# A change to a kernel

A Trainium2 kernel in raw Bass. Each change is traced through the code before it is run; then its result is given, and at the end why.

## The inputs

From the reference program:

~~~python
D_MODEL = 1024
BATCH = 1
SEQ = 512
DEPTH = 2
DEC_BATCH = 8
DEC_SEQ = 4
PAST_LEN = 2048
PAGE_SIZE = 128
N_GLA = (DEPTH + 1) // 2
N_MLA = DEPTH // 2
ALPHA = (2.0 * DEPTH) ** 0.25
BETA = (8.0 * DEPTH) ** -0.25
LN_EPS = 1e-5
RMS_EPS = 1e-6
NEG_INF = -1e30
GLA_HEADS = 4
GLA_DK = D_MODEL // 2 // GLA_HEADS
GLA_DV = D_MODEL // GLA_HEADS
GLA_GATE_RANK = 16
GLA_TAU = 16.0
GLA_CHUNK = 64
GLA_IN = 2 * GLA_HEADS * GLA_DK + 2 * GLA_HEADS * GLA_DV + GLA_GATE_RANK
MLA_HEADS = D_MODEL // 128
MLA_D_NOPE = 128
MLA_D_ROPE = 64
MLA_D_V = 128
MLA_Q_LORA = 3 * D_MODEL // 4
MLA_KV_LORA = D_MODEL // 4
MLA_IN = MLA_Q_LORA + MLA_KV_LORA + MLA_D_ROPE
ROPE_THETA = 10000.0
Q_BLOCK = 128
PEER_HEADS = 8
PEER_N_KEYS = 128
PEER_N_EXPERTS = PEER_N_KEYS ** 2
PEER_TOPK = 16
PEER_D_QUERY = 256
PEER_BLOCK = 128
kernel_name = 'hybrid_gla_mla_peer_step'
~~~

The reference program's inputs, by name, type and shape:

~~~text
x_prompt: float32 [1, 512, 1024]
x_sample: float32 [8, 4, 1024]
c_prompt: float32 [1, 1024]
c_sample: float32 [8, 1024]
cache_ckv: float32 [1, 160, 128, 256]
cache_krope: float32 [1, 160, 128, 64]
state_gla: float32 [1, 8, 4, 128, 256]
page_table: int32 [8, 16]
ada_w: float32 [2, 1024, 6144]
ada_b: float32 [2, 6144]
ln_g: float32 [2, 2, 1024]
ln_b: float32 [2, 2, 1024]
gla_w_in: float32 [1, 1024, 3088]
gla_w_g2: float32 [1, 16, 512]
gla_b_g: float32 [1, 512]
gla_norm_g: float32 [1, 256]
gla_w_o: float32 [1, 1024, 1024]
mla_w_in: float32 [1, 1024, 1088]
mla_g_q: float32 [1, 768]
mla_g_kv: float32 [1, 256]
mla_w_uq: float32 [1, 768, 1536]
mla_w_uk: float32 [1, 256, 8, 128]
mla_w_uv: float32 [1, 256, 8, 128]
mla_w_o: float32 [1, 1024, 1024]
peer_w_q: float32 [2, 1024, 2048]
peer_k1: float32 [2, 128, 128]
peer_k2: float32 [2, 128, 128]
peer_u: float32 [2, 16384, 1024]
peer_v: float32 [2, 16384, 1024]
~~~

## The kernel

This version passes the check below. Parts that the changes do not touch are left out, as marked.

~~~python
import numpy as np
import concourse.bass as bass
from concourse import mybir
from contextlib import ExitStack
F32 = mybir.dt.float32
F32R = mybir.dt.float32r
I32 = mybir.dt.int32
U32 = mybir.dt.uint32
ALU = mybir.AluOpType
ACT = mybir.ActivationFunctionType
AX = mybir.AxisListType.X
P = 128
D = 1024
KC = D // P
SEQ, DEC_B, DEC_T, PAST, PAGE = 512, 8, 4, 2048, 128
NS_TOK = DEC_B * DEC_T
N = SEQ + NS_TOK
HALF = N // 2
TILES = [(i, P) for i in range(SEQ // P)] + [(SEQ // P, NS_TOK)]
NT = len(TILES)
NSEQ = 1 + DEC_B
ALPHA = 4.0 ** 0.25
LN_EPS, RMS_EPS, NEG = 1e-5, 1e-6, -1e30
GH, GDK, GDV, GCH, GTAU = 4, 128, 256, 64, 16.0
# ... lines 25 to 28 left out
PH, NK, TOPK = 8, 128, 16
TROWS, TCOLS = 4, 4
TCAND = TROWS * TOPK + (TOPK - TROWS) * TCOLS
RING = 8
SLOT = 1024
TPG = 4
NBLK = N // 32
# ... lines 36 to 39 left out
PICK = 3
ND = PICK * P
ROWS = TPG + 1
SPREAD = P // NS_TOK
DBLK = ND // 32
STREAM = 32
HEAD_TURNS, CLOSE_TURNS, IN_BUFS, OUT_BUFS = 70, 20, 2, 3
# ... lines 47 to 49 left out
    at, out = 0, {}
# ... lines 51 to 63 left out
    ps, js = p[:NS_TOK], j[:, :NS_TOK]
# ... lines 65 to 87 left out
        self.eng, self.sem, self.n = eng, sem, 0
# ... lines 89 to 98 left out
        self.sem, self.base = sem, base
# ... lines 100 to 103 left out
        self.buf, self.landed, self.used = buf, landed, used
        self.loaded = self.taken = 0
    def load(self, sp, src):
        n = self.loaded
        if n >= RING:
            sp.wait_ge(self.used, n - RING + 1)
        sp.dma_start(self.buf[:, n % RING, 0:src.shape[-1]], src).then_inc(self.landed[n % RING], 16)
        self.loaded = n + 1
    def load_loop(self, sp, srcs, first, count):
        base = self.loaded
# ... lines 114 to 123 left out
        self.taken = n + 1
        return self.buf[:, n % RING, :]
class Arena:
    def __init__(self, buf, width):
        self.buf, self.width, self.at = buf, width, 0
    def __call__(self, *shape, at=None):
        n = int(np.prod(shape))
        if at is not None:
            self.at = at
        a = self.buf[:, self.at:self.at + n]
        self.at += n
        assert self.at <= self.width, (self.at, self.width)
        if len(shape) == 2:
            a = a.rearrange("p (a b) -> p a b", b=shape[1])
        elif len(shape) == 3:
            a = a.rearrange("p (a b c) -> p a b c", b=shape[1], c=shape[2])
        elif len(shape) == 4:
            a = a.rearrange("p (a b c d) -> p a b c d", b=shape[1], c=shape[2], d=shape[3])
        return a
def cols(tile, np_):
    return slice(tile * P, tile * P + np_)
def build(nc, d):
    ctx = ExitStack()
    with ctx:
        sb = lambda name, w, dt=F32: ctx.enter_context(nc.sbuf_tensor(name, [P, w], dt))
        sem = lambda name: ctx.enter_context(nc.semaphore(name))
# ... lines 150 to 153 left out
        def mark(name, per_use):
            handle, base = shared.get(name, (None, 0))
            handle = handle or sem(name)
            shared[name] = (handle, base + per_use)
            return Mark(handle, base)
        ring_buf = sb("ring", RING * SLOT)[:, :].rearrange("p (s c) -> p s c", c=SLOT)
# ... lines 160 to 162 left out
        modT = sb("modT", 2 * 4 * KC * NSEQ)[:, :].rearrange("p (l w k s) -> p l w k s", l=2, w=4, s=NSEQ)
        lay, ncon = const_layout()
        con = sb("con", ncon)
        arena_w, pick_exp_w = 34360, 11100
# ... lines 167 to 171 left out
        arena_buf = sb("arena", arena_w)
        ps = ctx.enter_context(nc.psum_tensor("ps", [P, 8, 512], F32))
# ... lines 174 to 181 left out
        K = {name: con[:, a:a + n] for name, (a, n) in lay.items()}
        ident = K["ident"]
        ring = Ring(ring_buf, [sem(f"slot{i}_landed") for i in range(RING)], sem("slots_used"))
        used = ring.used
        con_in, x_in, stage_over = sem("con_in"), sem("x_in"), sem("stage_over")
        dve_chain = Steps(nc.vector, sem("dve_step"))
        stages, plan = [], [0]
        def reserve(n):
            plan[0] += n
            return plan[0] - n
        def transpose(pe, out, in_):
            return pe.transpose(out, in_, ident[0:in_.shape[0], 0:in_.shape[0]])
# ... lines 194 to 229 left out
        class RowsOfU:
# ... lines 231 to 274 left out
            def steps(self, e, a, b):
                for n in range(a, b):
                    self.step(e, n)
# ... lines 278 to 282 left out
            def turn(self, e, a, b):
                for n in range(a, b):
                    got, out = self.buffers(n)
                    e.wait_ge(*self.landed[n % IN_BUFS](16 * (n // IN_BUFS + 1)))
                    if n >= OUT_BUFS:
                        self.here(e, n - OUT_BUFS)
                    e.transpose(out.rearrange("p (b k r) -> p k b r", b=4, k=KC),
                                got.rearrange("p (k b r) -> p k b r", b=4, k=KC)).then_inc(self.turned.sem, 1)
# ... lines 291 to 299 left out
            def copy_on_act(self, e, n, h):
# ... lines 301 to 305 left out
                e.activation(o, ps[:, 3 + h, :].rearrange("p (k a r) -> p k a r", k=4, a=4), ACT.Copy).then_inc(self.copied.sem, 1)
        def pair(b):
            return ps[:, b:b + 2, 0:HALF]
        def halves(a):
# ... lines 310 to 315 stand in the diff
                k = CGROUPS * step + j
                mm = pe.matmul(ps[rows_of_cgroup(j), bank, :], cond[:, k], slot_of(k)[:, h * 512:(h + 1) * 512],
                               start=(step == 0), stop=(step == KSTEPS - 1), skip_group_check=True)
                if last_use:
                    mm.then_inc(used, 1)
# ... lines 321 to 331 stand in the diff
            colT_ps, colT_done = mark("u_turn_ps", 1).sem, mark("u_turned", 2).sem
            parts_done, rows_ps = mark("q_var__ada_parts", G6), mark("qT_ps__ada_rows_ps", G6)
# ... lines 334 to 350 left out
            def pe(e):
# ... lines 352 to 360 left out
                for n in range(G6):
# ... lines 362 to 368 left out
                    if n:
                        fold(n - 1)
# ... lines 371 to 377 stand in the diff
                mm.then_inc(colT_ps, 1)
            def dve(e):
                e.memset(cond, 0.0).then_inc(cond_ready, 1)
                e.wait_ge(bias_in, 16)
                def row_out(n):
                    e.wait_ge(*rows_ps(n + 1))
                    o = slice(n * D, (n + 1) * D)
                    b = 4 + 2 * (n % 2)
                    e.tensor_tensor(rows[0:NSEQ, o], ps[0:NSEQ, b:b + 2, :].rearrange("p a b -> p (a b)"),
                                    bias[0:NSEQ, o], ALU.add).then_inc(row_done, 1)
                for n in range(G6):
                    e.wait_ge(used, base + RING * (n + 1))
                    if n >= 2:
                        e.wait_ge(*rows_ps(n - 1))
                    b = 2 * (n % 2)
                    e.tensor_copy(parts[:, n % 2], ps[:, b:b + 2, :].rearrange("p a b -> p (a b)")).then_inc(parts_done.sem, 1)
# ... lines 394 to 407 stand in the diff
            xT_ps, hT_done, tmp_done = mark("xT_ps", KC + 1), mark("hT_done", KC), mark("hT_tmp", 2)
# ... lines 409 to 427 left out
            def dve(e):
# ... lines 429 to 432 left out
                e.wait_ge(*tmp_done(1))
# ... lines 434 to 452 stand in the diff
            def sp(e):
# ... lines 454 to 463 left out
            def pe(e):
                if w_o is not None:
                    for g in range(2):
                        def bank_free(t):
                            if g and t >= 3:
# ... lines 469 to 486 stand in the diff
                    [DEC_B, DEC_T, D])).then_inc(rows_in.sem, 16)
                r = 2 * l + which
                e.dma_start(lng, d["ln_g"][r:r + 1, :].broadcast_to([P, D])).then_inc(rows_in.sem, 16)
# ... lines 490 to 496 left out
            def dve(e):
# ... lines 498 to 513 stand in the diff
                def statistics(t, np_):
                    r, one = slice(0, np_), slice(t, t + 1)
                    for g in range(2):
                        ins = e.bn_stats(st[r, t, g], x[r, t, g * 512:(g + 1) * 512])
                    D_(ins)
                    D_(e.bn_aggr(mv[r, t], st[r, t].rearrange("p a b -> p (a b)")))
                    e.tensor_scalar(rstd[r, one], mv[r, t, 1:2], LN_EPS, None, ALU.add).then_inc(var_ready.sem, 1)
# ... lines 521 to 549 left out
        def stage_gla(turner):
# ... lines 551 to 569 left out
            normg = A(GDV)
# ... lines 571 to 577 stand in the diff
            first = lambda name, n: mark(name, n).sem
            g_ps, lsp_done, g_done = first("g_ps__dot_done", NT), first("lsp_done__coef_ready", NT), first("g_done__acc_done", NT)
            B_ps, B_done, D_done, exp_done, kd_done = first("B_ps__dots_gelu", NT), sem("B_done"), sem("D_done"), sem("exp_done"), sem("kd_done")
            vr_done, ket_ps, ket_done = sem("vr_done"), first("ket_ps__v_hi", NT), first("ket_done__u_lo", NT)
            att_ps, att_done, ds_ps, ds_done = first("att_ps__v_lo", NT), first("att_done", NT), sem("ds_ps"), sem("ds_done")
            o_ps = sem("o_ps")
# ... lines 584 to 589 left out
            def sp(e):
# ... lines 591 to 598 left out
                turner.steps(e, 16, 26)
# ... lines 600 to 606 stand in the diff
            def pool(e):
# ... lines 608 to 625 stand in the diff
                    slot = ring.take(e)
# ... lines 627 to 672 left out
                for t, np_ in TILES:
                    for h in range(GH):
# ... lines 675 to 680 stand in the diff
                        e.wait_ge(oT_done, t)
# ... lines 682 to 684 left out
                for t in range(4):
# ... lines 686 to 688 left out
                    for u in range(2):
# ... lines 690 to 693 left out
                        for h in range(GH):
# ... lines 695 to 700 stand in the diff
                        e.wait_ge(o_read, t)
                    for h in range(GH):
# ... lines 703 to 705 left out
                        for u in range(2):
                            n = 2 * t + u
                            if n:
                                mm = e.matmul(o[u * GCH:(u + 1) * GCH], qk[:, h, n * GCH:(n + 1) * GCH],
                                              states[:, n % 3, h * GDV:(h + 1) * GDV], start=False, stop=(u == 1), skip_group_check=True)
# ... lines 711 to 716 stand in the diff
                e.wait_ge(att_done, 5)
                e.wait_ge(qsel_done, 2)
                e.wait_ge(o_read, 4)
                for h in range(GH):
                    o = ps[0:NS_TOK, 2 + h // 2, (h % 2) * GDV:(h % 2 + 1) * GDV]
                    e.matmul(o, attT[0:NS_TOK, 0, h * P:h * P + NS_TOK], vtok[0:NS_TOK, 4, h * GDV:(h + 1) * GDV],
# ... lines 723 to 731 stand in the diff
                        e.wait_ge(ds_done, NCHUNK + max(n - 1, 0))
                        for b in (2 * q, 2 * q + 1):
                            mm = e.matmul(ps[:, 6 + n % 2, (b % 2) * GDV:(b % 2 + 1) * GDV], kem[0:NS_TOK, b, :],
                                          vtok[0:NS_TOK, 4, h * GDV:(h + 1) * GDV], start=True, stop=True)
# ... lines 736 to 741 stand in the diff
                def head_out(m):
                    e.wait_ge(used, base + m + 1)
# ... lines 744 to 766 left out
                for g in range(4):
                    for t, np_ in TILES:
# ... lines 769 to 777 stand in the diff
            def dve(e):
# ... lines 779 to 834 left out
                def statistics(t, np_):
                    o = lambda h: o_of(np_, h)
                    e.wait_ge(o_ps, t + 1 if t < 4 else 8)
                    for h in range(GH):
                        ins = e.bn_stats(st[0:np_, h], o(h))
                    S_(ins)
                    for h in range(GH):
                        ins = e.bn_aggr(mv[0:np_, h], st[0:np_, h])
                    S_(ins)
                    e.tensor_scalar(rstd[0:np_], mv[0:np_, :, 1], LN_EPS, None, ALU.add).then_inc(ovar, 1)
                def normalise(t, np_):
                    o = lambda h: o_of(np_, h)
                    e.wait_ge(ostd, t + 1)
                    S_(e.reciprocal(rstd[0:np_], rstd[0:np_]))
                    if t:
                        e.wait_ge(oT_ps, t)
                    for h in range(GH):
                        ins = e.tensor_scalar(onorm[0:np_, h * GDV:(h + 1) * GDV], o(h), mv[0:np_, h, 0:1], rstd[0:np_, h:h + 1],
                                              ALU.subtract, ALU.mult)
                    ins.then_inc(o_read, 1)
                    e.wait_ge(o_read, t + 1)
                    v = onorm[0:np_].rearrange("p (h v) -> p h v", h=GH)
                    S_(e.tensor_tensor(v, v, normg[0:np_].unsqueeze(1).broadcast_to([np_, GH, GDV]), ALU.mult))
                    e.wait_ge(vr_done, 20)
                    e.tensor_tensor(onorm[0:np_], onorm[0:np_], rtok[0:np_, t], ALU.mult).then_inc(on_done, 1)
# ... lines 860 to 868 left out
                def next_state(n):
# ... lines 870 to 872 left out
                    for h in range(GH):
# ... lines 874 to 878 left out
                        else:
# ... lines 880 to 885 stand in the diff
# ... lines 886 to 891 left out
                    else:
                        e.wait_ge(o_ps, 3)
# ... lines 894 to 899 stand in the diff
                        e.wait_ge(ds_ps, NCHUNK + 4 * h)
                    for b in range(DEC_B):
                        ins = e.tensor_scalar(kem[0:NS_TOK, b], gtok[0:NS_TOK, 4, h * P:(h + 1) * P], K["seqsel"][0:NS_TOK, b:b + 1],
# ... lines 903 to 921 stand in the diff
            here = len(stages)
# ... lines 923 to 1191 left out
        def stage_gates(l, turner):
            A = Arena(arena_buf, arena_w)
            slotT = A(3, N)
            NBLK = DBLK
# ... lines 1196 to 1238 left out
                        e.matmul(o, K["fold"], parts[:, h], start=True, stop=True).then_inc(rows_ps.sem, 1)
# ... lines 1240 to 1282 left out
                    e.dma_start(d["mod"][:, G6 * D:], rows[0:NSEQ]).then_inc(rows_io.sem, 16)
# ... lines 1284 to 1355 left out
            def sp(e):
# ... lines 1357 to 1374 left out
                if ada:
                    turner.all_here(e)
                    e.dma_start(bias[0:NSEQ], d["ada_b"][:, G6 * D:].broadcast_to([NSEQ, G6 * D])).then_inc(bias_in.sem, 16)
                    with e.Fori(1, G6) as i:
                        rows_in(i)
# ... lines 1380 to 1388 stand in the diff
            v_rows_buf = A(TPG, D)
            spread = v_rows_buf[:, 0].rearrange("p (k n) -> p k n", k=KC)
            dots, coef = A(ROWS), A(ROWS)
            flat = hT_buf[:, :]
# ... lines 1393 to 1409 stand in the diff
            def sp(e):
                def turn(i, first=False):
                    for j in range(RING):
                        n, tt = base + j, j % TPG
                        if first:
                            e.wait_ge(used, n - RING + 1)
                        else:
                            e.wait_ge(*(u_lo if j < TPG else v_lo)(i * TPG + (tt + 1 - TPG)))
                        t = i * TPG + tt
                        src = d["peer_uT"][l, bass.ds(t, 1)].rearrange("a p c -> (a p) c") if j < TPG else d["peer_v"][l][:, bass.ds(t * D, D)]
                        e.dma_start(ring_buf[:, n % RING, :], src).then_inc(ring.landed[n % RING], 16)
# ... lines 1421 to 1432 left out
            def pe(e):
                def hidden(t, tt):
# ... lines 1435 to 1437 left out
                    for k in range(KC):
                        m = slice(k * P, (k + 1) * P)
                        for n, (w, v) in enumerate(((hi, 0), (hi, 1), (lo, 0))):
# ... lines 1441 to 1464 stand in the diff
                e.wait_ge(*h_split(1))
# ... lines 1466 to 1472 left out
                def turn(i):
                    hidden(i + 1, 0)
                    hidden(i + 1, 1)
                    output(i)
                    hidden(i + 1, 2)
                    hidden(i + 1, 3)
# ... lines 1479 to 1483 left out
            def act(e):
                def hi_part(t, j):
# ... lines 1486 to 1489 left out
                    else:
                        e.activation(vR[:, tt, 0], ring_buf[:, n % RING, :], ACT.Copy).then_inc(v_hi.sem, 1)
                def gelu(t, tt):
# ... lines 1493 to 1502 stand in the diff
                def picked_gelu(c):
                    e.wait_ge(*dot_done(c * ROWS + ROWS))
                    e.activation(dots, dots, ACT.Gelu).then_inc(gelu_done.sem, 1)
                def turn(t, v, first=False, last=False, load=True):
                    e.wait_ge(*h_ps(t * TPG + 1))
                    hi_part(t, 2)
                    gelu(t, 0)
# ... lines 1510 to 1517 stand in the diff
                        hi_part(t + 1, 0)
# ... lines 1519 to 1574 left out
            def dve(e):
                def u_part(t, tt):
                    e.wait_ge(*u_hi(t * TPG + (tt + 1)))
                    e.tensor_tensor(uR[:, tt % 2, 1], ring_buf[:, (base + tt) % RING, :], uR[:, tt % 2, 0].bitcast(F32), ALU.subtract).then_inc(u_lo.sem, 1)
                def v_part(t, tt):
                    e.wait_ge(*v_hi(t * TPG + (tt + 1)))
# ... lines 1581 to 1591 stand in the diff
                        e.wait_ge(*coef_ready(c))
                    row = u_got[j]
                    e.scalar_tensor_tensor(out=row, in0=row, scalar=1.0, in1=xrow[:, j // TPG], op0=ALU.mult, op1=ALU.mult,
                                           accum_out=dots[:, j:j + 1]).then_inc(dot_done.sem, 1)
# ... lines 1596 to 1599 left out
                def accumulate(c, j):
                    e.wait_ge(*v_here[j](c * 16 + 16))
                    if j == 0:
                        e.wait_ge(*coef_ready(c + 1))
                    if not (isinstance(c, int) and c == 0 and j == 0):
                        e.wait_ge(*acc_done(c * ROWS + j))
# ... lines 1606 to 1623 stand in the diff
                    multiply(t, 0, v)
                    u_part(t, 3)
                    multiply(t, 1, v)
                def second_half(t, v, last=False, rows=True):
# ... lines 1628 to 1640 left out
                    a_lo(t, 2)
# ... lines 1642 to 1648 stand in the diff
                u_part(0, 0)
                u_part(0, 1)
                for v in range(2):
                    e.wait_ge(*xrow_ps(v + 1))
                    b = 4 + 2 * v
# ... lines 1654 to 1684 stand in the diff
                e.sem_inc(used, turns * RING)
# ... lines 1686 to 2172 left out
                e.tensor_tensor(fold_f, K["fold"].unsqueeze(1).broadcast_to(sh), back.unsqueeze(2).broadcast_to(sh), ALU.mult).then_inc(side_dve, 1)
# ... lines 2174 to 2182 left out
        def peer(l, turner):
            stages.append(stage_modulate(l, 1))
# ... lines 2185 to 2191 stand in the diff
        stages.append(stage_gla(rows0))
        stages.append(stage_close(0, 0, w_o="gla_wo", turner=rows0))
# ... lines 2194 to 2197 left out
        stages.append(stage_close(1, 0, w_o="mla_wo", turner=rows1))
# ... lines 2199 to 2244 left out
    ins = {
        "con": con, "rope_tok": rope_tok, "rope_feat": rope_feat,
        "cT": cat([a["c_prompt"], a["c_sample"]]).T.reshape(KC, P, NSEQ).transpose(1, 0, 2).reshape(P, -1),
        "ada_w": a["ada_w"].reshape(2, KC, P, 6, D).transpose(0, 3, 1, 2, 4).reshape(-1, P, D),
        "ada_b": a["ada_b"].reshape(1, -1),
        "x": cat([a["x_prompt"].reshape(SEQ, D), a["x_sample"].reshape(NS_TOK, D)]),
# ... lines 2251 to 2282 left out
    d["mod"] = nc.dram_tensor("mod_rows", (NSEQ, 12 * D), F32, kind="Internal").ap()
# ... lines 2284 to 2298 left out
~~~

## The check

Each version is built for the chip and then run in the instruction-level simulator with its race detector on. The run must end, and the outputs must be finite and agree with the reference within bounds. A version can fail by a data race, a semaphore race, a deadlock, NaN or inf, wrong values, a read of memory that it has not written, or a refusal by the build. The simulator fills memory that was never written with NaN and refuses most reads of bytes that still belong to an earlier tile. The race detector takes semaphore waits and drains, with what follows from them, as order. Queue order serves between TensorE's matmuls and transposes, except in the row-tile case below; on another engine it does not order a compute instruction's write after an earlier compute instruction's read, whatever the distance. It also counts as data races, when nothing orders them, two engines on one PSUM bank and 32-partition quadrant, reads included; two matmuls from different row tiles of one tiling mode into one bank and quadrant; and two Pool instructions in which different Q7 cores both read or both write the same 16 partitions, the cores being counted from each operand's start partition. A wait on an engine's compute instruction covers its earlier compute instructions. Most reads of SBUF or PSUM bytes last written under another tensor's name are refused, padding included.

## Change 1, to the kernel above

~~~diff
--- before.py
+++ after.py
@@ -310,6 +310,8 @@
             return a.rearrange("p (h n) -> p h n", h=2)
         CGROUPS = 4
         KSTEPS = KC // CGROUPS
+        FIRST_ROWS, LAYER_ROWS = 2, 6
+        conditioning = lambda: Arena(arena_buf, arena_w)(KC, NS_TOK, at=arena_w - KC * NS_TOK)
         rows_of_cgroup = lambda j: slice(NS_TOK * j, NS_TOK * (j + 1))
         def ada_partial(pe, bank, cond, slot_of, h, step, last_use):
             for j in range(CGROUPS):
@@ -321,11 +323,11 @@
             return mm
         def stage_ada():
             A = Arena(arena_buf, arena_w)
-            G6 = 6
+            G6 = FIRST_ROWS
             rows, bias = A(G6 * D), A(G6 * D)
             cT = A(KC, NSEQ)
-            cond = A(KC, NS_TOK)
             parts = A(2, D)
+            cond = conditioning()
             base = reserve(G6 * RING)
             c_in, bias_in, cond_ready = mark("u_turn_in0", 16).sem, mark("ada_bias_io", 32).sem, mark("u_copied", 2).sem
             row_done, rows_saved = sem("mod_row_done"), bias_in
@@ -371,7 +373,7 @@
                 fold(G6 - 1)
                 ring.taken = G6 * RING
                 e.wait_ge(row_done, G6)
-                for w, q in enumerate((0, 1, 3, 4)):
+                for w, q in enumerate((0, 1)):
                     for k in range(KC):
                         o = (w * KC + k) * NSEQ
                         mm = transpose(e, ps[:, 0, o:o + NSEQ], rows[0:NSEQ, q * D + k * P:q * D + (k + 1) * P])
@@ -394,14 +396,14 @@
                     if n:
                         row_out(n - 1)
                 row_out(G6 - 1)
-                columns_out(e, 0, 0, colT_ps, 1, colT_done)
+                columns_out(e, 0, 0, colT_ps, 1, colT_done, 0, 2)
             return sp, pe, act, dve, pool
-        def columns_out(e, l, bank, ready, n, done):
+        def columns_out(e, l, bank, ready, n, done, a=0, b=4):
             e.wait_ge(ready, n)
-            v = ps[:, bank, 0:4 * KC * NSEQ].rearrange("p (w r) -> p w r", w=4)
-            o = modT[:, l].rearrange("p w k s -> p w (k s)")
-            e.tensor_copy(o[:, 0:4:2], v[:, 0:4:2]).then_inc(done, 1)
-            e.tensor_scalar(o[:, 1:4:2], v[:, 1:4:2], 1.0, None, ALU.add).then_inc(done, 1)
+            v = ps[:, bank, 0:(b - a) * KC * NSEQ].rearrange("p (w r) -> p w r", w=b - a)
+            o = modT[:, l, a:b].rearrange("p w k s -> p w (k s)")
+            e.tensor_copy(o[:, 0:b - a:2], v[:, 0:b - a:2]).then_inc(done, 1)
+            e.tensor_scalar(o[:, 1:b - a:2], v[:, 1:b - a:2], 1.0, None, ALU.add).then_inc(done, 1)
         def stage_modulate(l, which):
             A = Arena(arena_buf, arena_w)
             tmp = A(KC, DEC_B, DEC_T)
@@ -434,19 +436,18 @@
                 o = hT[:, :, SEQ:N].rearrange("p k (s t) -> p k s t", t=DEC_T)
                 e.tensor_tensor(o, tmp, spread(shift), ALU.add).then_inc(tmp_done.sem, 1)
             return sp, pe, act, dve, lambda e: None
-        def stage_close(l, which, w_o=None, yT=None, turner=None):
+        def stage_close(l, which, w_o=None, turner=None):
             A = Arena(arena_buf, arena_w)
-            if yT is not None:
-                y_sample = A(D, at=KC * ND)
+            y_picked, y_sample = A(D), A(D)
             gate = A(2, D)
             lng, lnb = A(D), A(D)
             z = A(2, 512)
             st, mv = A(NT, 2, 6), A(NT, 2)
             rstd, shift = A(NT), A(NT)
             rows_in, z_ready, var_ready, std_ready, coef_ready, x_std, x_gained = (mark(*s) for s in (
-                ("gate_rows_in", 64), ("out_gated", 2 * NT), ("var_ready", NT), ("std_ready", NT), ("norm_coef", NT),
+                ("gate_rows_in", 64), ("out_gated", 2 * NT), ("var_ready__mod_cols_ps", NT), ("std_ready__mod_cols", NT), ("norm_coef", NT),
                 ("x_standard", NT), ("x_gained", NT)))
-            tps = mark("y_tok_ps", NT - 1) if yT is not None else None
+            folded = mark("y_sample_folded", 1) if w_o is None else None
             out_rows = RowProduct(2, reserve(8)) if w_o is not None else None
             here = len(stages)
             y0 = (l * 6 + (5 if which else 2)) * D
@@ -469,18 +470,9 @@
                                 e.wait_ge(*z_ready(t - 2))
                         out_rows.group(e, hT, lambda t: (5 * g + t) % 8, bank_free)
                 else:
-                    for t, np_ in TILES:
-                        if t == 4:
-                            e.wait_ge(*z_ready(2))
-                        if t == PICK:
-                            continue
-                        if t > PICK:
-                            for g in range(2):
-                                mm = e.matmul(ps[0:np_, 2 * (t % 4) + g, :], K["fold"], y_sample[:, g * 512:(g + 1) * 512], start=True, stop=True)
-                        else:
-                            for k in range(KC):
-                                mm = transpose(e, ps[0:np_, 2 * (t % 4) + k // 4, (k % 4) * P:(k % 4 + 1) * P], yT[:, k, cols(t, np_)])
-                        mm.then_inc(tps.sem, 1)
+                    for g in range(2):
+                        mm = e.matmul(ps[0:NS_TOK, g, :], K["fold"], y_sample[:, g * 512:(g + 1) * 512], start=True, stop=True)
+                    mm.then_inc(folded.sem, 1)
             def act(e):
                 e.dma_start(gate[:, 0], d["mod"][0:1, y0:y0 + D].broadcast_to([P, D])).then_inc(rows_in.sem, 16)
                 e.dma_start(gate[0:NS_TOK, 1], d["mod"][1:NSEQ, y0:y0 + D].unsqueeze(1).broadcast_to(
@@ -498,16 +490,20 @@
                 D_ = dve_chain
                 gated = [0]
                 def residual(t, np_, g):
+                    c = slice(g * 512, (g + 1) * 512)
                     if w_o is not None:
                         out_rows.wait(e, g, t)
-                        b = (5 * g + t) % 8
+                        y = ps[0:np_, (5 * g + t) % 8, :]
+                    elif t < PICK:
+                        y = ps[0:np_, 2 + 2 * t + g, :]
+                    elif t == PICK:
+                        y = y_picked[:, c]
                     else:
-                        e.wait_ge(*tps(t + 1 - (t >= PICK)))
-                        b = 2 * (t % 4) + g
+                        e.wait_ge(*folded(1))
+                        y = ps[0:np_, g, :]
                     i = gated[0]
                     gated[0] += 1
-                    c = slice(g * 512, (g + 1) * 512)
-                    e.tensor_tensor(z[0:np_, i % 2], ps[0:np_, b, :], gate[0:np_, t // 4, c], ALU.mult).then_inc(z_ready.sem, 1)
+                    e.tensor_tensor(z[0:np_, i % 2], y, gate[0:np_, t // 4, c], ALU.mult).then_inc(z_ready.sem, 1)
                     e.wait_ge(*z_ready(i + 1))
                     D_(e.scalar_tensor_tensor(out=x[0:np_, t, c], in0=x[0:np_, t, c], scalar=ALPHA,
                                               in1=z[0:np_, i % 2], op0=ALU.mult, op1=ALU.add))
@@ -571,7 +567,18 @@
             st, mv = A(GH, 6), A(GH, 2)
             rstd = A(GH)
             last, last_s = A(GH, NCHUNK), A(GH, DEC_B)
-            base = reserve(24)
+            MROWS = LAYER_ROWS - FIRST_ROWS
+            UNITS = 2 * MROWS
+            bias, cond = A(D), conditioning()
+            parts = tmpA
+            mod_row = lambda r: (bias if r == 0 else vtok[:, r - 1])[0:NSEQ]
+            S0_of = lambda h: S0[:, h] if h < 2 else ke.rearrange("p h n -> p (h n)")[:, 0:DEC_B * GDV] if h == 2 else \
+                gtok[:, 0:4].rearrange("p t c -> p (t c)")
+            mod_io = mark("ada_bias_io", 16 * 2 * MROWS)
+            parts_ps, parts_done = mark("score_ps__ada_parts_ps", MROWS), mark("q_var__ada_parts", UNITS)
+            rows_ps, rows_done = mark("qT_ps__ada_rows_ps", UNITS), mark("qT_done__ada_rows", UNITS)
+            colT_ps, colT_done = mark("var_ready__mod_cols_ps", 1), mark("std_ready__mod_cols", 2)
+            base = reserve(24 + RING * MROWS)
             vr = RowProduct(4, base + 8)
             small_in = sem("gla_small_in")
             qk_done, gl_ps, gl_done = sem("qk_done"), sem("gl_ps"), sem("gl_done")
@@ -600,7 +607,14 @@
                 weights(16, 20)
                 turner.steps(e, 26, 36)
                 weights(20, 24)
-                turner.steps(e, 36, HEAD_TURNS)
+                turner.steps(e, 36, 46)
+                for r, n in enumerate((52, 56, 62, HEAD_TURNS)):
+                    for j in range(RING):
+                        if r == 0 and j == 4:
+                            turner.steps(e, 46, n)
+                        ring.load(e, d["ada_w"][(FIRST_ROWS + r) * RING + j])
+                    if r:
+                        turner.steps(e, (52, 56, 62)[r - 1], n)
                 turner.flush(e, HEAD_TURNS)
                 for t, np_ in TILES:
                     e.dma_start(x[0:np_, t, :], d["x"][t * P:t * P + np_, :]).then_inc(x_in, 16)
@@ -608,18 +622,36 @@
                 e.dma_start(wgl, d["gla_wgl"]).then_inc(small_in, 16)
                 e.dma_start(wg2[0:17], d["gla_wg2"]).then_inc(small_in, 16)
                 e.dma_start(normg, d["gla_norm_g"].broadcast_to([P, GDV])).then_inc(small_in, 16)
-                for h in range(2):
-                    e.dma_start(S0[:, h].rearrange("p (b v) -> p b v", b=DEC_B), d["state_gla"][:, h].rearrange("b k v -> k b v")).then_inc(S0_in[h], 16)
+                def state_in(h):
+                    e.dma_start(S0_of(h).rearrange("p (b v) -> p b v", b=DEC_B), d["state_gla"][:, h].rearrange("b k v -> k b v")).then_inc(S0_in[h % 2], 16)
+                def bias_in(r):
+                    q = (FIRST_ROWS + r) * D
+                    e.dma_start(mod_row(r), d["ada_b"][:, q:q + D].broadcast_to([NSEQ, D])).then_inc(mod_io.sem, 16)
+                def row_out(r):
+                    q = (FIRST_ROWS + r) * D
+                    e.wait_ge(*rows_done(2 * r + 2))
+                    e.dma_start(d["mod"][:, q:q + D], mod_row(r)).then_inc(mod_io.sem, 16)
+                state_in(0)
+                state_in(1)
+                bias_in(0)
+                e.wait_ge(ket_ps, NT)
+                state_in(2)
+                for r in range(1, MROWS):
+                    e.wait_ge(o_ps, r)
+                    bias_in(r)
                 e.wait_ge(ds_done, NCHUNK)
+                state_in(3)
                 e.dma_start(d["o_gla_p"].rearrange("h k v -> k h v"),
                             states[:, NCHUNK % 3].rearrange("p (h v) -> p h v", h=GH)).then_inc(sp_out, 16)
                 for h in range(GH):
                     e.wait_ge(ds_done, NCHUNK + 4 * (h + 1))
-                    v = S0[:, h % 2].rearrange("p (b v) -> p b v", b=DEC_B)
+                    v = S0_of(h).rearrange("p (b v) -> p b v", b=DEC_B)
                     e.dma_start(d["o_gla_s"][:, h].rearrange("b k v -> k b v"), v).then_inc(s_out[h % 2], 16)
-                    e.wait_ge(s_out[h % 2], 16 * (h // 2 + 1))
-                    if h + 2 < GH:
-                        e.dma_start(v, d["state_gla"][:, h + 2].rearrange("b k v -> k b v")).then_inc(S0_in[h % 2], 16)
+                for r in range(MROWS):
+                    row_out(r)
+                for h in range(2):
+                    e.wait_ge(s_out[h], 32)
+                e.wait_ge(*mod_io(16 * 2 * MROWS))
                 e.wait_ge(sp_out, 16)
             def pe(e):
                 def head_product(m):
@@ -675,6 +707,23 @@
                         mm = transpose(e, ps[0:np_, t, h * P:(h + 1) * P], ke[:, h, cols(t, np_)])
                     mm.then_inc(ket_ps, 1)
                 e.wait_ge(ket_done, NT)
+                def mod_products(i):
+                    r, h = divmod(i, 2)
+                    if i:
+                        e.wait_ge(*rows_done(i))
+                    for step in range(KSTEPS):
+                        if h == 0:
+                            for k in range(CGROUPS * step, CGROUPS * (step + 1)):
+                                n = mod_slot + r * RING + k
+                                e.wait_ge(ring.landed[n % RING], 16 * (n // RING + 1))
+                        mm = ada_partial(e, 4, cond, lambda k: ring_buf[:, (mod_slot + k) % RING], h, step, h == 1)
+                    if h == 0:
+                        mm.then_inc(parts_ps.sem, 1)
+                def mod_fold(i):
+                    e.wait_ge(*parts_done(i + 1))
+                    e.matmul(ps[0:NS_TOK, 4, :], K["fold"], parts, start=True, stop=True).then_inc(rows_ps.sem, 1)
+                mod_slot = ring.taken
+                ring.taken += RING * MROWS
                 def out_tile(t, np_):
                     e.wait_ge(on_done, t + 1)
                     if t:
@@ -695,6 +744,8 @@
                             mm = e.matmul(ps[:, 6 + h // 2, (h % 2) * GDV:(h % 2 + 1) * GDV], gtok[r, t, h * P:(h + 1) * P],
                                           vtok[r, t, h * GDV:(h + 1) * GDV], start=True, stop=True)
                         mm.then_inc(ds_ps, 1)
+                        if u == 0 and t:
+                            mod_products(t - 1)
                     e.wait_ge(att_done, t + 1)
                     e.wait_ge(ds_done, 2 * t + 1)
                     if t:
@@ -711,6 +762,7 @@
                     mm.then_inc(o_ps, 1)
                     if t:
                         out_tile(t - 1, P)
+                        mod_fold(t - 1)
                 for h in range(GH):
                     mm = e.matmul(ps[0:NS_TOK, 5, h * P:h * P + NS_TOK], qk[:, GH + h, SEQ:N], qk[:, h, SEQ:N], start=True, stop=True)
                 mm.then_inc(att_ps, 1)
@@ -723,9 +775,10 @@
                              start=True, stop=False, skip_group_check=True)
                     e.wait_ge(S0_in[h % 2], 16 * (h // 2 + 1))
                     for b in range(DEC_B):
-                        mm = e.matmul(o, qsel[:, h, b * NS_TOK:(b + 1) * NS_TOK], S0[:, h % 2, b * GDV:(b + 1) * GDV],
+                        mm = e.matmul(o, qsel[:, h, b * NS_TOK:(b + 1) * NS_TOK], S0_of(h)[:, b * GDV:(b + 1) * GDV],
                                       start=False, stop=(b == DEC_B - 1), skip_group_check=True)
                     mm.then_inc(o_ps, 1)
+                    mod_products(3 + h)
                     e.wait_ge(kem_done, h + 1)
                     for q in range(4):
                         n = 4 * h + q
@@ -736,6 +789,15 @@
                         mm.then_inc(ds_ps, 1)
                     if h == 0:
                         out_tile(3, P)
+                    mod_fold(3 + h)
+                mod_products(UNITS - 1)
+                mod_fold(UNITS - 1)
+                e.wait_ge(*rows_done(6))
+                for w in range(2):
+                    for k in range(KC):
+                        o = (w * KC + k) * NSEQ
+                        mm = transpose(e, ps[:, 5, o:o + NSEQ], mod_row(1 + w)[:, k * P:(k + 1) * P])
+                mm.then_inc(colT_ps.sem, 1)
                 out_tile(4, NS_TOK)
             def act(e):
                 S_ = Steps(e, sem("gla_act_step"))
@@ -769,9 +831,19 @@
                         vr.wait(e, g, t)
                         o = (vtok if g < 2 else rtok)[0:np_, t, (g % 2) * 512:(g % 2 + 1) * 512]
                         e.activation(o, ps[0:np_, bank_vr(g, t), :], ACT.Copy if g < 2 else ACT.Silu).then_inc(vr_done, 1)
+                def mod_parts(i):
+                    if i % 2:
+                        e.wait_ge(used, base + 24 + RING * (i // 2 + 1))
+                    else:
+                        e.wait_ge(*parts_ps(i // 2 + 1))
+                    e.activation(parts, ps[:, 4, :], ACT.Copy).then_inc(parts_done.sem, 1)
                 for t, np_ in TILES:
+                    if t == 4:
+                        for i in range(4, UNITS - 1):
+                            mod_parts(i)
                     e.wait_ge(ovar, t + 1)
                     e.activation(rstd[0:np_], rstd[0:np_], ACT.Sqrt).then_inc(ostd, 1)
+                    mod_parts(t if t < 4 else UNITS - 1)
                     e.wait_ge(oT_ps, t + 1)
                     v = ps[:, 0:2, :].rearrange("p b (k n) -> p (b k) n", k=4)
                     e.activation(hT[:, :, cols(t, np_)], v[:, :, 0:np_], ACT.Copy).then_inc(oT_done, 1)
@@ -880,6 +952,12 @@
                             ins = e.tensor_copy(states[:, 1, c], dS)
                     ins.then_inc(ds_done, 1)
                     e.wait_ge(ds_done, n + 1)
+                def mod_row_made(i):
+                    r, h = divmod(i, 2)
+                    e.wait_ge(*mod_io(16 * (r + 1)))
+                    e.wait_ge(*rows_ps(i + 1))
+                    o = mod_row(r)[:, h * 512:(h + 1) * 512]
+                    e.tensor_tensor(o, ps[0:NSEQ, 4, :], o, ALU.add).then_inc(rows_done.sem, 1)
                 mask_att(0, P)
                 next_state(0)
                 for t in range(4):
@@ -894,6 +972,8 @@
                         S_(e.memset(attT[:, 0], 0.0))
                         mask_att(4, NS_TOK)
                     normalise(t, P)
+                    if t:
+                        mod_row_made(t - 1)
                     turner.turn(e, 53 + 2 * t, 54 + 2 * t)
                 for h in range(GH):
                     if h:
@@ -903,19 +983,24 @@
                                               None, ALU.mult)
                     ins.then_inc(kem_done, 1)
                     e.wait_ge(S0_in[h % 2], 16 * (h // 2 + 1))
+                    if h == GH - 1:
+                        statistics(4, NS_TOK)
                     for q in range(4):
                         n = 4 * h + q
                         e.wait_ge(ds_ps, NCHUNK + n + 1)
                         for b in (2 * q, 2 * q + 1):
-                            s = S0[:, h % 2, b * GDV:(b + 1) * GDV]
-                            ins = e.scalar_tensor_tensor(out=s, in0=s, scalar=last_s[:, h, b:b + 1],
+                            v = S0_of(h)[:, b * GDV:(b + 1) * GDV]
+                            ins = e.scalar_tensor_tensor(out=v, in0=v, scalar=last_s[:, h, b:b + 1],
                                                          in1=ps[:, 6 + n % 2, (b % 2) * GDV:(b % 2 + 1) * GDV], op0=ALU.mult, op1=ALU.add)
                         ins.then_inc(ds_done, 1)
-                        if q % 2:
-                            turner.turn(e, 60 + 2 * h + q // 2, 61 + 2 * h + q // 2)
-                statistics(4, NS_TOK)
-                turner.turn(e, 68, HEAD_TURNS)
-                normalise(4, NS_TOK)
+                        if q and h < GH - 1:
+                            turner.turn(e, 59 + 3 * h + q, 60 + 3 * h + q)
+                    if h == GH - 1:
+                        turner.turn(e, 69, HEAD_TURNS)
+                        normalise(4, NS_TOK)
+                    mod_row_made(3 + h)
+                mod_row_made(UNITS - 1)
+                columns_out(e, 0, 5, *colT_ps(1), colT_done.sem, 2, 4)
             return sp, pe, act, dve, pool
         def stage_search(l, turner):
             A = Arena(arena_buf, arena_w)
@@ -1380,9 +1465,8 @@
             return sp, pe, act, dve, pool
         def stage_experts(l, turner):
             A = Arena(arena_buf, pick_exp_w)
-            Y = A(KC, ND)
-            y_sample = A(D)
-            gel = [Y[:, 0], Y[:, 1], A(ND), A(ND)]
+            acc, y_sample = A(D), A(D)
+            gel = A(TPG, ND)
             gt = [x.rearrange("p t c -> p (t c)")[:, v * DBLK * P:(v + 1) * DBLK * P].rearrange("p (b n) -> p b n", n=P) for v in range(2)]
             assert 2 * DBLK * P <= 3 * D
             xrow = A(2, D)
@@ -1393,17 +1477,14 @@
             u_got = [flat[:, j * D:(j + 1) * D] for j in range(TPG)] + [x[:, 3]]
             v_got = [v_rows_buf[:, j] for j in range(TPG)] + [x[:, 4]]
             hR, aR, uR, vR = hD, aD, uD, vD
-            ACC, KEPT = 6, 2
-            acc = ps[:, ACC:ACC + 2, :].rearrange("p b n -> p (b n)")
             turns = NK // TPG
             base = reserve(turns * RING)
             n_slots = TPG * turns
             g_in = [mark(f"G_stored{v}", 16 * turns // 2) for v in range(2)]
-            h_ps, h_read, a_hi_done, a_done, y_ps, y_read = (mark(*s) for s in (
-                ("H_ps", n_slots), ("H_read", n_slots + 2), ("A_hi", n_slots), ("A_done", n_slots + 2),
-                ("Y_ps", KC * turns + 1), ("Y_read", (KC - KEPT) * turns + 2)))
+            h_ps, h_read, a_hi_done, a_done, y_ps = (mark(*s) for s in (
+                ("H_ps", n_slots), ("H_read", n_slots + 2), ("A_hi", n_slots), ("A_done", n_slots + 2), ("Y_ps", n_slots + TPG)))
             u_hi, v_hi, u_lo, v_lo, g_mul = (mark(s, n_slots) for s in ("W_hi", "ket_ps__v_hi", "ket_done__u_lo", "att_ps__v_lo", "G_multiplied"))
-            h_split, zeroed, xrow_ps, xrow_done = mark("h_split", 3), mark("Y_zero", 3), mark("oT_done__xrow_ps", 2), mark("o_read__xrow_done", 2)
+            h_split, zeroed, xrow_ps, xrow_done = mark("h_split", 3), mark("Y_zero", 2), mark("oT_done__xrow_ps", 2), mark("o_read__xrow_done", 2)
             dot_done, coef_ready, acc_done, gelu_done = (mark(*s) for s in (
                 ("g_ps__dot_done", ROWS * turns), ("lsp_done__coef_ready", turns), ("g_done__acc_done", ROWS * turns), ("B_ps__dots_gelu", turns)))
             u_here, v_here = ([mark(f"{k}_row{j}", 16 * turns) for j in range(ROWS)] for k in "uv")
@@ -1441,24 +1522,18 @@
                             mm = e.matmul(ps[:, tt % 2, 0:ND], w[:, m], hR[:, v, k], start=(k == 0 and n == 0), stop=(k == KC - 1 and n == 2))
                     mm.then_inc(h_ps.sem, 1)
                 def output(t):
-                    e.wait_ge(*v_lo(t * TPG + TPG))
-                    e.wait_ge(*a_done(t * TPG + (TPG + 2)))
                     whole = isinstance(t, int)
-                    for m in range(KC):
-                        if m >= KEPT:
-                            e.wait_ge(*y_read(t * (KC - KEPT) + (m - KEPT + 1)))
-                        rows = slice(m * P, (m + 1) * P)
-                        for tt in range(TPG):
-                            hi, lo = vR[:, tt, 0], vR[:, tt, 1]
-                            for n, (w, v) in enumerate(((hi, 0), (hi, 1), (lo, 0))):
-                                begins, ends = tt == 0 and n == 0, tt == TPG - 1 and n == 2
-                                if m < KEPT:
-                                    mm = e.matmul(ps[:, 2 + m, 0:ND], w[:, rows], aR[:, v, tt],
-                                                  start=(begins and whole and t == 0), stop=(ends and whole and t == turns - 1))
-                                else:
-                                    mm = e.matmul(ps[:, 4 + m % 2, 0:ND], w[:, rows], aR[:, v, tt], start=begins, stop=ends)
+                    for tt in range(TPG):
+                        e.wait_ge(*v_lo(t * TPG + (tt + 1)))
+                        e.wait_ge(*a_done(t * TPG + (tt + 3)))
+                        begins, ends = whole and t == 0 and tt == 0, whole and t == turns - 1 and tt == TPG - 1
+                        for i in range(PICK):
+                            for g in range(2):
+                                for n, (a, v) in enumerate(((0, 0), (0, 1), (1, 0))):
+                                    mm = e.matmul(ps[:, 2 + 2 * i + g, :], aR[:, a, tt, cols(i, P)], vR[:, tt, v, g * 512:(g + 1) * 512],
+                                                  start=(begins and n == 0), stop=(ends and n == 2))
                         mm.then_inc(y_ps.sem, 1)
-                e.sem_inc(y_ps.sem, 1)
+                e.sem_inc(y_ps.sem, TPG)
                 for k in range(KC):
                     mm = transpose(e, ps[:, 4 + k // 4, (k % 4) * P:(k % 4 + 1) * P], hT[:, k, cols(PICK, P)])
                 mm.then_inc(xrow_ps.sem, 1)
@@ -1493,10 +1568,10 @@
                     e.wait_ge(*h_ps(t * TPG + (tt + 1)))
                     if not (isinstance(t, int) and t == 0):
                         e.wait_ge(*a_done(t * TPG + (tt - 1)))
-                    e.activation(gel[tt], ps[:, tt % 2, 0:ND], ACT.Gelu).then_inc(h_read.sem, 1)
+                    e.activation(gel[:, tt], ps[:, tt % 2, 0:ND], ACT.Gelu).then_inc(h_read.sem, 1)
                 def a_hi(t, tt):
                     e.wait_ge(*g_mul(t * TPG + (tt + 1)))
-                    e.activation(aR[:, 0, tt], gel[tt], ACT.Copy).then_inc(a_hi_done.sem, 1)
+                    e.activation(aR[:, 0, tt], gel[:, tt], ACT.Copy).then_inc(a_hi_done.sem, 1)
                 def gates(t, v):
                     src = d["G"][0:DBLK].rearrange("b p c -> p b c")[:, :, bass.ds(t * (TPG * 32), TPG * 32)]
                     e.dma_start(gt[v], src).then_inc(g_in[v].sem, 16)
@@ -1510,8 +1585,8 @@
                     e.wait_ge(*h_ps(t * TPG + 2))
                     hi_part(t, 3)
                     gelu(t, 1)
-                    e.wait_ge(*y_ps(t * KC + 1))
                     for j in range(TPG, RING):
+                        e.wait_ge(*y_ps(t * TPG + (j - TPG + 1)))
                         hi_part(t, j)
                     if not last:
                         e.wait_ge(*h_ps(t * TPG + 3))
@@ -1581,11 +1656,11 @@
                     e.tensor_tensor(vR[:, tt, 1], ring_buf[:, (base + TPG + tt) % RING, :], vR[:, tt, 0].bitcast(F32), ALU.subtract).then_inc(v_lo.sem, 1)
                 def multiply(t, tt, v):
                     e.wait_ge(*h_read(t * TPG + (tt + 3)))
-                    g = gel[tt].rearrange("p (b n) -> p b n", n=32)
+                    g = gel[:, tt].rearrange("p (b n) -> p b n", n=32)
                     e.tensor_tensor(g, g, gt[v][:, :, tt * 32:(tt + 1) * 32], ALU.mult).then_inc(g_mul.sem, 1)
                 def a_lo(t, tt):
                     e.wait_ge(*a_hi_done(t * TPG + (tt + 1)))
-                    e.tensor_tensor(aR[:, 1, tt], gel[tt], aR[:, 0, tt].bitcast(F32), ALU.subtract).then_inc(a_done.sem, 1)
+                    e.tensor_tensor(aR[:, 1, tt], gel[:, tt], aR[:, 0, tt].bitcast(F32), ALU.subtract).then_inc(a_done.sem, 1)
                 def dot(c, j):
                     e.wait_ge(*u_here[j](c * 16 + 16))
                     if j == 0 and not (isinstance(c, int) and c == 0):
@@ -1606,18 +1681,13 @@
                     o = acc if j < TPG else y_sample
                     e.scalar_tensor_tensor(out=o, in0=v_got[j], scalar=coef[:, j:j + 1], in1=o, op0=ALU.mult, op1=ALU.add
                                            ).then_inc(acc_done.sem, 1)
-                def add_y(t, first=False):
+                def picked_rows(t, first=False):
                     if not first:
                         coefficients(t - 1)
-                    for m in range(KC):
-                        if m >= KEPT:
-                            e.wait_ge(*y_ps(t * KC + (m + 2)))
-                            e.tensor_tensor(Y[:, m], Y[:, m], ps[:, 4 + m % 2, 0:ND], ALU.add).then_inc(y_read.sem, 1)
-                        if m < TPG:
-                            if not first:
-                                accumulate(t - 1, m)
-                        else:
-                            dot(t, m - TPG)
+                        for j in range(TPG):
+                            accumulate(t - 1, j)
+                    for j in range(TPG):
+                        dot(t, j)
                 def first_half(t, pair_of, v):
                     u_part(t, 2)
                     e.wait_ge(*g_in[v](pair_of * 16 + 16))
@@ -1642,7 +1712,6 @@
                     if rows:
                         dot(t - 1, TPG)
                     a_lo(t, 3)
-                e.sem_inc(y_read.sem, 2)
                 e.sem_inc(a_done.sem, 2)
                 e.wait_ge(*h_split(2))
                 e.tensor_tensor(hR[:, 1], hT[:, :, 0:ND], hR[:, 0].bitcast(F32), ALU.subtract).then_inc(h_split.sem, 1)
@@ -1654,31 +1723,28 @@
                     e.tensor_copy(xrow[:, v].rearrange("p (a k r) -> p k a r", a=4, k=KC),
                                   ps[:, b:b + 2, :].rearrange("p b (k a r) -> p (b k) a r", a=4, r=STREAM)).then_inc(xrow_done.sem, 1)
                 e.wait_ge(*xrow_done(2))
-                e.memset(Y[:, KEPT:].rearrange("p k n -> p (k n)"), 0.0).then_inc(zeroed.sem, 1)
                 e.memset(acc, 0.0).then_inc(zeroed.sem, 1)
                 e.memset(y_sample, 0.0).then_inc(zeroed.sem, 1)
-                e.wait_ge(*zeroed(3))
+                e.wait_ge(*zeroed(2))
                 first_half(0, 0, 0)
                 second_half(0, 0, rows=False)
                 first_half(1, 0, 1)
-                add_y(0, first=True)
+                picked_rows(0, first=True)
                 second_half(1, 1)
                 with e.Fori(0, turns // 2 - 2) as i:
                     for u in (1, 2):
                         first_half(i * 2 + (u + 1), i + 1, (u + 1) % 2)
-                        add_y(i * 2 + u)
+                        picked_rows(i * 2 + u)
                         second_half(i * 2 + (u + 1), (u + 1) % 2)
                 first_half(turns - 2, turns // 2 - 1, 0)
-                add_y(turns - 3)
+                picked_rows(turns - 3)
                 second_half(turns - 2, 0)
                 first_half(turns - 1, turns // 2 - 1, 1)
-                add_y(turns - 2)
+                picked_rows(turns - 2)
                 second_half(turns - 1, 1, last=True)
-                add_y(turns - 1)
+                picked_rows(turns - 1)
                 accumulate(turns - 2, TPG)
                 dot(turns - 1, TPG)
-                for m in range(KEPT):
-                    e.tensor_copy(Y[:, m], ps[:, 2 + m, 0:ND])
                 coefficients(turns - 1)
                 for j in range(ROWS):
                     accumulate(turns - 1, j)
@@ -2185,7 +2251,7 @@
             stages.append(stage_search(l, turner))
             stages.append(stage_gates(l, turner))
             stages.append(stage_experts(l, turner))
-            stages.append(stage_close(l, 1, yT=Arena(arena_buf, arena_w)(KC, ND)))
+            stages.append(stage_close(l, 1))
         stages.append(stage_ada())
         stages.append(stage_modulate(0, 0))
         rows0 = RowsOfU(0)
~~~

### Trace

1. Hunks in order.
 - Constants: `FIRST_ROWS, LAYER_ROWS = 2, 6`; `conditioning()` is the last 256 columns of the arena (34104 to 34360).
 - `stage_ada`: `G6 = FIRST_ROWS`, `cond` moves to the arena's end, and only rows 0 and 1 become columns.
 - `columns_out`: takes a range `a:b` of the four column kinds.
 - `stage_close`: loses `yT`; reads y from PSUM banks 2 to 7, `y_picked`, or the fold in banks 0 and 1.
 - `stage_gla` declarations: four modulation rows, eight half-row units, bank 4, new marks, `base = reserve(24 + RING * MROWS)`.
 - GLA `sp`: 32 more ring loads between turner steps.
 - GLA `pool`: `state_in`, `bias_in`, `row_out`.
 - GLA `pe`, `act`, `dve`: `mod_products`, `mod_fold`, `mod_parts`, `mod_row_made`; turns renumbered.
 - `stage_experts`: output is now token-major in banks 2 to 7; `Y`, `add_y` and `y_read` go; `acc` goes to SBUF.
 - `peer`: calls `stage_close(l, 1)`.

2. `stage_ada` and `columns_out`. With a=0, b=2, `v` is 144 columns of bank 0: w=0 is copied, w=1 gets +1. With a=2, b=4 the source is bank 5, filled from `mod_row(1 + w)`, which are rows 3 and 4. The four kinds are the old rows 0, 1, 3, 4, so the mapping agrees. `for n in range(G6)` with two rows still meets `used >= base + 8*(n+1)`.

3. Does `cond` survive until GLA? `stage_modulate` and GLA allocate from offset 0 of the same arena; `cond` is at 34104. GLA's full allocation is left out, so its total cannot be formed. No printed line shows an overlap.

4. Ring numbering in GLA. Head weights take indices base+0 to base+23. Row r, slot j is index base+24+8r+j. `Ring.load` runs `sp.wait_ge(self.used, n - RING + 1)`, so row r, slot j waits for `used >= base+17+8r+j`. Row 0 waits for base+17 to base+24, which the head weights supply. Row 1 waits for base+25 to base+32.

5. Who supplies base+25? `ada_partial` increments `used` only with `last_use`, here `h == 1`. So unit 1 (r=0, h=1) gives base+25 to base+32, unit 3 gives the next eight and unit 5 the next. ACT's wait in `mod_parts(1)`, base+24+8, agrees.

6. When is unit 1 issued? PE runs `if u == 0 and t: mod_products(t - 1)`: unit 0 at t=1, unit 1 at t=2, unit 2 at t=3, then units 3 to 6 in the decode heads. Unit 1 begins with `e.wait_ge(*rows_done(1))`.
 That increment is `mod_row_made(0)`, on DVE at t=1, after `normalise(t, P)` and before `turner.turn(e, 53 + 2 * t, 54 + 2 * t)`. DVE's queue is strict FIFO by the Trainium skill, so everything DVE has queued before that point must have been passed, including its waits.

7. What has DVE queued before it? At t=0 it runs `turner.turn(e, 53, 54)`. `turn` waits on `self.landed[n % IN_BUFS](16 * (n // IN_BUFS + 1))`, with IN_BUFS = 2: turn 53 needs the 27th load into input buffer 1. Turn 54 lies between visible turns 53 and 55, hence in the left-out part of the t=1 trip, before `mod_row_made(0)`.

8. Which SP line loads input 53? The loop runs over `(52, 56, 62, HEAD_TURNS)`. At r=0: loads j=0..3, then `steps(e, 46, 52)`, which is steps 46 to 51, then loads j=4..7. At r=1: all eight loads come first, and only after them `turner.steps(e, (52, 56, 62)[r - 1], n)`, steps 52 to 55.
 So step 53 sits behind a wait for `used >= base+25` up to base+32.

9. Could step n load further ahead? `step` itself is left out. Two input buffers allow at most inputs n+1 and n+2 once turn n is done. Steps through 51 could then at best have loaded input 53; turn 54 would still need a later step. The totals, 70 steps for 70 turns followed by `flush`, suit a step that loads its own n. Either reading leaves DVE short before `mod_row_made(0)`.

10. The chain on paper. SP at row 1 waits for base+25; PE's unit 1 must issue it; unit 1 waits for `rows_done` 1; DVE must pass turns 53 and 54; those wait for SP steps behind the row 1 loads. Another supplier of `used` in GLA would break it, but all 24 head slots are already counted, and the printed code has only `ada_partial` past base+24.

11. Later rows show the same shape. Row 2 loads need unit 3, which needs `mod_row_made(2)` at t=3, after turn 57 and the turn 58 before it; the steps before those loads end at 55. Row 3 loads need unit 5, hence `mod_row_made(4)`, after turn 65 (59+3+3); steps end at 61. That gap is four, more than two buffers could cover, so the finding does not depend on the hidden body of `step`.

12. Turn numbering itself: for h=0..2, q=1..3 gives turns 60 to 68, then 69. No turn is lost.

13. Bank 4 in GLA: `parts_ps` (even units) or `used` (odd units) precedes ACT's copy, `mod_fold` waits for `parts_done`, and the next unit waits for `rows_done`. The ket user of bank 4 at t=4 is closed by `e.wait_ge(ket_done, NT)`.

14. `mod_row(1..3)` reuse `vtok[:, 0..2]`. Pool issues `bias_in(r)` after `o_ps >= r`, which covers PE's o and ds reads for tile r-1. State 3 lands in `gtok[:, 0:4]` after `ds_done >= NCHUNK`, so ds reads are over.

15. Experts: `output` waits for `a_done >= 4t+tt+3`, where two were pre-added, so a_lo of that slot is covered. Only the first product of each bank at t=0 starts a group; later ones accumulate. Banks 4 to 7 held the xrow transposes; whether PE waits for `xrow_done` before output(0) is left out.

16. Ranking. The cycle is in layer 0's first GLA stage, follows from queue order alone and is met on every schedule; nothing printed before it fails. Steps 3 and 15 leave only unseen lines. The forecast is a stop in GLA: SP, PE and DVE waiting on one another for ever.

Verdict before the run: it deadlocks (chance of passing: 8 in 100).

### Result

The version deadlocked.

~~~text
DeadlockException: Deadlock detected!
simulate(): machine quiescent with 33 timeline(s) still parked — deadlock:
  core 0 I-11877: parked on SemWait { wait: SyncWait { sync_type: semaphore, id: 115, ant_name: Some("u_turn_in0"), wait_mode: sem_ge_imm, wait_value: Some(448), wait_reg: None }, receive_overhead_ns: 11 }
  core 0 I-17783: parked on SemWait { wait: SyncWait { sync_type: semaphore, id: 153, ant_name: Some("o_ps"), wait_mode: sem_ge_imm, wait_value: Some(2), wait_reg: None }, receive_overhead_ns: 8 }
  core 0 I-3848: parked on SemWait { wait: SyncWait { sync_type: semaphore, id: 152, ant_name: Some("ds_done"), wait_mode: sem_ge_imm, wait_value: Some(3), wait_reg: None }, receive_overhead_ns: 29 }
  core 0 I-501: parked on SemWait { wait: SyncWait { sync_type: semaphore, id: 109, ant_name: Some("slots_used"), wait_mode: sem_ge_imm, wait_value: Some(41), wait_reg: None }, receive_overhead_ns: 0 }
  core 0 I-9303: parked on SemWait { wait: SyncWait { sync_type: semaphore, id: 155, ant_name: Some("o_var__rms_var"), wait_mode: sem_ge_imm, wait_value: Some(1), wait_reg: None }, receive_overhead_ns: 8 }
[cut]
~~~

## Trying a fix

Steps 8, 10 and 11 found it. `u_turn_in0` 448 is 16 from `stage_ada` plus 16 * 27, likely turn 52; `slots_used` 41 is base 16 + 25, row 1's first load. The message is cut. The steps must precede the row loads whose releasing units need their turns.

~~~diff
--- before.py
+++ after.py
@@ -609,11 +609,10 @@
                 weights(20, 24)
                 turner.steps(e, 36, 46)
-                for r, n in enumerate((52, 56, 62, HEAD_TURNS)):
+                for r, (a, b) in enumerate(((52, 58), (58, 62), (62, 68), (68, HEAD_TURNS))):
                     for j in range(RING):
                         if r == 0 and j == 4:
-                            turner.steps(e, 46, n)
+                            turner.steps(e, 46, a)
                         ring.load(e, d["ada_w"][(FIRST_ROWS + r) * RING + j])
-                    if r:
-                        turner.steps(e, (52, 56, 62)[r - 1], n)
+                    turner.steps(e, a, b)
                 turner.flush(e, HEAD_TURNS)
                 for t, np_ in TILES:
@@ -624,6 +623,10 @@
                 e.dma_start(normg, d["gla_norm_g"].broadcast_to([P, GDV])).then_inc(small_in, 16)
                 def state_in(h):
+                    if h > 1:
+                        e.wait_ge(S0_in[h % 2], 16)
                     e.dma_start(S0_of(h).rearrange("p (b v) -> p b v", b=DEC_B), d["state_gla"][:, h].rearrange("b k v -> k b v")).then_inc(S0_in[h % 2], 16)
                 def bias_in(r):
+                    if r:
+                        e.wait_ge(*mod_io(16 * r))
                     q = (FIRST_ROWS + r) * D
                     e.dma_start(mod_row(r), d["ada_b"][:, q:q + D].broadcast_to([NSEQ, D])).then_inc(mod_io.sem, 16)
@@ -648,4 +651,5 @@
                     v = S0_of(h).rearrange("p (b v) -> p b v", b=DEC_B)
                     e.dma_start(d["o_gla_s"][:, h].rearrange("b k v -> k b v"), v).then_inc(s_out[h % 2], 16)
+                e.wait_ge(*mod_io(16 * MROWS))
                 for r in range(MROWS):
                     row_out(r)
~~~

Steps now reach 57, 61 and 67 before rows 1, 2 and 3, whose units need turns 54, 58 and 65; those steps need no turn that waits for the next row. The deadlock hid early increments on `S0_in` and `mod_io`, ordered after neither wait nor counted increments; the added Pool waits order them. The hidden body of `step`, the arena total and the use of `tmpA` remain risks. Chance of passing: 72 in 100.

The patched version passed the check.

The pass confirms that moving the steps ahead removes the stop; the patched version was not run on a chip. It cures the fault and keeps all four rows in GLA. It gives up some early weight loading: row 1 now follows step 57, where it followed step 51. The forecast states early increments on `S0_in` and `mod_io` as facts. For `mod_io` the printed lines bear this out; for `S0_in`, left-out lines may already give the order. No run tested the added Pool waits alone. That "those steps need no turn that waits for the next row" rests on the unseen `step`.

## Why change 1 failed

The deciding rule comes from the code: a wait at a queue's head holds everything behind it. In the earlier kernel `turner.steps(e, 36, HEAD_TURNS)` had no such loads in between. The waits added to Pool's queue cannot release a stopped queue. A chip would be harmed too, though not run; the Trainium skill's page on hangs lists unsatisfiable semaphore waits as a cause.

The trace in hindsight. The verdict was right. Steps 8 to 10 decided it. The stop comes sooner than the chain of steps 7 and 10: DVE is likely parked at turn 52, not 53 or 54, and PE likely at t=1's first wait for `ds_done` to reach 3, before it reaches unit 1's `rows_done` wait. Step 9 rested on the unseen body of `step`; the result suggests that input 52 was not loaded with the steps through 51 issued. Step 11's later gaps recount correctly: turn 58 against steps to 55, turn 65 against steps to 61. The patched version's order removes both. Step 14 checks when Pool reuses the memory but not the semaphores: by the printed lines, `bias_in(1)` could raise `mod_io` before the first bias had landed and been waited for. The deadlock came first, so no run shows whether the check would have refused that. The pass shows that the unseen lines of steps 3 and 15 hold in the patched version.

To carry over. When blocking ring loads are inserted into a queue that also feeds another engine, find for each load the instruction that frees its slot, and check that every item which this same queue supplies, and which the other engines need before that instruction, is issued ahead of the load.
